# A change to a kernel

A Trainium2 kernel in Tile. Each change is traced through the code before it is run; then its result is given, and at the end why.

## The inputs

From the reference program:

~~~python
D_MODEL = 1024
BATCH = 1
SEQ = 256
DEPTH = 1
CHUNK = 64
LEFT_CHUNKS = 8
BAND = LEFT_CHUNKS + 1
N_HEADS = 16
HEAD_DIM = 64
D_ATTN = N_HEADS * HEAD_DIM
MAX_REL = 128
D_RNN = D_MODEL
N_RG_BLOCKS = 16
RG_BLOCK = D_RNN // N_RG_BLOCKS
CONV_W = 4
RG_C = 8.0
D_FF = ((8 * D_MODEL // 3 + 255) // 256) * 256
IN_COLS = 3 * D_ATTN + 2 * D_RNN + 2 * D_MODEL
EPS = 1e-6
NEG_INF = -1e30
DEPTH_2 = 2
N_A = DEPTH_2 // 2
N_B = DEPTH_2 - N_A
D_FF_2 = ((8 * D_MODEL // 3 + 127) // 128) * 128
FFN_RES_SCALE = 0.5
D_A = 2 * D_MODEL
CHUNK_2 = 128
SGU_GROUPS = 8
SGU_GROUP_DIM = D_A // SGU_GROUPS
SB_HEADS = 16
SB_HEAD_DIM = D_MODEL // SB_HEADS
SB_KV_HEADS = 4
SB_GROUP = SB_HEADS // SB_KV_HEADS
Q_BLOCK = 128
NORM_EPS = 1e-6
LN_EPS = 1e-5
_drawn_inputs = setup_inputs
def setup_inputs(seed=0):
    out = dict(first_inputs(seed))
    for name, value in second_inputs(seed + 1).items():
        if name != "x":
            out[name + "_2"] = value
    return out
def setup_inputs(seed=0):
    import zlib
    import numpy as np
    out = dict(_drawn_inputs(seed))
    spreads = {}
    factors = {'b_merge': 25.842,
     'conv_b': 3.2,
     'b_rg_r': 45.292,
     'b_rg_i': 30.01,
     'ffn_norm_2': 3.855,
     'mix_norm_2': 3.931,
     'a_ln_g_2': 32.289,
     'a_ln_b_2': 32.185,
     'a_b_s_2': 4.838,
     'kv_norm_2': 19.639,
     'final_norm_2': 8.295}
    for name, (base, spread) in spreads.items():
        noise = np.random.default_rng([zlib.crc32(name.encode()), seed]).standard_normal(out[name].shape)
        drawn = base * np.exp(spread * noise) if base else spread * noise
        out[name] = __import__('jax').numpy.asarray(drawn.astype(out[name].dtype))
    for name, factor in factors.items():
        out[name] = (out[name] * factor).astype(out[name].dtype)
    return out
~~~

## The kernel

This version passes the check below. Parts that the changes do not touch are left out, as marked.

~~~python
import numpy as np
import concourse.bacc as bacc
import concourse.bass as bass
import concourse.tile as tile
from concourse import mybir
from concourse.bass_utils import run_bass_kernel_spmd
from concourse.masks import make_identity
F32 = mybir.dt.float32
F32R = mybir.dt.float32r
BF16 = mybir.dt.bfloat16
AF = mybir.ActivationFunctionType
ALU = mybir.AluOpType
AX = mybir.AxisListType.X
PSUM = bass.MemoryType.PSUM
S = 256
D = 1024
# ... lines 17 to 22 left out
def ffn_plan(n):
    w, o = f"{n}_in", f"{n}_out"
    g = [[("K", w, kp, (0, NJ, 1, NJ + 1)) for kp in pair] for pair in ((0, 1), (2, 3))]
    for kind, i in ffn_order():
        if kind == "G":
            g.append([("A", w, i), ("A", w, NJ + i)])
        else:
            g.append([("R", o, 2 * i), ("R", o, 2 * i + 1)])
    return g
def ffn_order():
    seq, j, r = [("G", 2), ("G", 3), ("G", 4), ("R", 0)], 5, 1
    while j < NJ:
        for _ in range(2):
            if j < NJ:
                seq.append(("G", j))
                j += 1
        seq.append(("R", r))
        r += 1
    return seq + [("R", i) for i in range(r, NJ // 2)]
def kplan(w, cts):
    return [[("K", w, kp, cts) for kp in pair] for pair in ((0, 1), (2, 3))]
def aplan(w, cts):
# ... lines 45 to 50 stand in the diff
    g += aplan("w_in", range(48, 56))
    g += aplan("w_in", range(40, 48))
    g += kplan("w_in", (16, 17, 18, 19)) + kplan("w_in", (20, 21, 22, 23))
    g += aplan("w_in", (0, 8)) + rplan("rnn_out", 8)
    for j in range(1, 8):
        g += aplan("w_in", (j, 8 + j))
    g += rplan("attn_out", 8)
    g += kplan("w_o", (0, 1, 2, 3)) + kplan("w_o", (4, 5, 6, 7))
    g += ffn_plan("f0")
    g += ffn_plan("f1")
    for c in range(4):
        g += kplan("a_in", tuple(16 + 4 * c + i for i in range(4)))
    g += aplan("a_in", range(16)) + rplan("a_out", 16)
# ... lines 64 to 70 stand in the diff
PARAMS = [
    ("norm_mix_g", 8), ("conv_w", 32), ("conv_b", 8), ("b_r", 8), ("b_i", 8), ("lam", 8),
    ("b_merge", 16), ("norm_ffn_g", 8), ("final_norm_g", 8), ("ffn_norm", 32), ("mix_norm", 16),
    ("ln_g", 16), ("ln_b", 16), ("kv_norm", 8), ("final_norm", 8),
]
OFF = {}
NPAR = 0
for _n, _c in PARAMS:
    OFF[_n] = NPAR
    NPAR += _c
class Builder:
# ... lines 82 to 88 stand in the diff
        self.hl = {}
# ... lines 90 to 95 stand in the diff
        return self.wkp.tile([128, 2, 256], F32, tag="wk", name="wk")
    def acc(self):
        return self.accp.tile([128, 2, 256], F32, tag="acc", name="acc")
    def load(self, cuts=(0, 2048)):
        g = self.loads
        if g >= len(PLAN):
            return
        self.loads += 1
        t = self.rawp.tile([128, 2048], F32, tag="raw", name="raw")
        for a, b in zip(cuts, cuts[1:]):
            self.nc.sync.dma_start(t[:, a:b], self.dram["w"][g, :, a:b])
        self.raw[g] = t
    def prep(self, pieces=1):
        n = self.preps
        g, c = divmod(n, 2)
        if g >= len(PLAN):
            return
        self.preps += 1
        nc = self.nc
        raw = self.raw[g][:, c * 1024:(c + 1) * 1024]
        h = self.hlp.tile([128, 1024], F32R, tag="h", name="h")
        l = self.hlp.tile([128, 1024], F32R, tag="l", name="l")
        w = 1024 // pieces
        for i in range(pieces):
            s = slice(i * w, (i + 1) * w)
            nc.scalar.activation(h[:, s], raw[:, s], AF.Copy)
            nc.vector.tensor_tensor(l[:, s], raw[:, s], h[:, s].bitcast(F32), op=ALU.subtract)
        self.hl[n] = (h, l)
        if c == 1:
            del self.raw[g]
            if self.loads < g + 1 + NRAW:
                self.load()
    def spawn(self, gen):
        self.gens.append(gen)
    def rounds(self, n=2):
        for _ in range(n):
            keep = []
            for g in self.gens:
                try:
                    next(g)
                    keep.append(g)
                except StopIteration:
                    pass
            self.gens = keep
    def drain(self):
        while self.gens:
            self.rounds(1)
# ... lines 143 to 152 stand in the diff
            self.prep()
    def mm(self, out, lhsT, rhs, start, stop):
        self.nc.tensor.matmul(out, lhsT, rhs, start=start, stop=stop, skip_group_check=True)
    def mm3(self, out, wh, wl, xh, xl, start, stop):
        self.mm(out, wh, xh, start, False)
        self.mm(out, wh, xl, False, False)
        self.mm(out, wl, xh, False, stop)
    def pe_k(self, h, l, kp, xs, outs):
        XH, XL = xs
        order = [(kk, o) for kk in range(2) for o in range(4)]
        if kp == 3:
            order = [(kk, o) for o in range(4) for kk in range(2)]
        for kk, o in order:
            k = 2 * kp + kk
            s = slice(kk * 512 + o * 128, kk * 512 + o * 128 + 128)
            self.mm3(outs[o], h[:, s], l[:, s], XH[:, k, :], XL[:, k, :],
                     start=(k == 0 and o % 2 == 0), stop=(k == 7))
    def pe_a(self, h, l, xs, out, first):
        XH, XL = xs
        for k in range(8):
            s = slice(k * 128, k * 128 + 128)
            self.mm3(out, h[:, s], l[:, s], XH[:, k, :], XL[:, k, :], start=(first and k == 0), stop=(k == 7))
    def pe_r(self, h, l, zh, zl, accs, first, last):
        for o in range(8):
            s = slice(o * 128, o * 128 + 128)
            self.mm3(accs[o // 2][:, o % 2, :], h[:, s], l[:, s], zh, zl,
                     start=(first and o % 2 == 0), stop=last)
    def pe_nat(self, h, l, kp, xs, banks):
        XH, XL = xs
        for kk in range(2):
# ... lines 183 to 213 left out
    def rpow(self, dst, src):
        self.nc.gpsimd.tensor_tensor(dst, src, self.mhalf[:, 0:src.shape[1]], op=ALU.pow)
# ... lines 216 to 222 left out
        self.R, self.rcol = (self.Rkv, self.rckv) if kv else (self.Rt, self.rc)
# ... lines 224 to 226 left out
    def stats_b(self):
        self.bcast_mm(self.st, 1, self.rcol, False)
        self.nc.scalar.activation(self.R, self.st[:, 1, :], AF.Copy)
# ... lines 230 to 232 left out
        self.nc.vector.tensor_tensor(dst, bank, self.Rpair(), op=ALU.mult)
    def hl_split(self, src, zh, zl):
        self.nc.scalar.activation(zh, src, AF.Copy)
        self.nc.vector.tensor_tensor(zl, src, zh.bitcast(F32), op=ALU.subtract)
    def resid(self, p, bank, scale):
        if scale == 1.0:
            self.nc.vector.tensor_tensor(self.X[p], bank, self.X[p], op=ALU.add)
        else:
            self.nc.vector.scalar_tensor_tensor(self.X[p], bank, scale, self.X[p], op0=ALU.mult, op1=ALU.add)
    def setup(self):
        nc, dram = self.nc, self.dram
        self.P = self.sb("par", [128, NPAR])
        self.X = [self.sb(f"x{p}", [128, 2, 256]) for p in range(4)]
        self.XS = (self.sb("xh", [128, 8, 256], F32R), self.sb("xl", [128, 8, 256], F32R))
        self.RR = [self.sb(f"rr{i}", [128, 8, 256], F32R) for i in range(4)]
        self.SA = self.sb("sa", [128, 8 * 259])
        self.SL = {c: self.sb("s" + c, [128, 2048]) for c in "bcdfgh"}
        self.ident = self.sb("ident", [128, 128])
        self.ones = self.sb("ones", [128, 128])
        self.mhalf = self.sb("mhalf", [128, 2])
        self.Rt = self.sb("rt", [128, 256])
        self.R1 = self.sb("r1t", [128, 256])
        self.Rkv = self.sb("rkv", [128, 256])
        self.rckv = self.sb("rckv", [128, 2])
        self.v2 = self.sb("v2", [128, 2])
        self.rc = self.sb("rc", [128, 2])
# ... lines 259 to 267 stand in the diff
        self.load((0, 1024, 2048))
        self.load()
        make_identity(nc, self.ident)
# ... lines 271 to 276 stand in the diff
        return [t[:, i * w:(i + 1) * w].rearrange("p (a b) -> p a b", b=256) for i in range(n)]
    def start_k(self, kinds, outs, mids=None):
        for gi in range(2):
            self.group(kinds, lambda c, h, l, s: self.pe_k(h, l, s[2], self.XS, outs))
    def block1(self):
        nc, dram = self.nc, self.dram
        SA, SL, RR = self.SA, self.SL, self.RR
        g = lambda k: ("norm_mix_g", k)
        for p in range(4):
            self.split_h(p, self.X, g, self.XS)
            self.split_l(p, self.X, g, self.XS)
            self.prep(2 if p == 0 else 1)
        self.squares(self.X, self.sq)
        while self.preps < LA:
            self.prep()
        xr = SA.rearrange("p (a b) -> p a b", b=259)
        nc.gpsimd.memset(xr[:, :, 0:3], 0.0)
        gw = SL["h"].rearrange("p (a b) -> p a b", b=128)
        nc.gpsimd.dma_start(gw, dram["gates"])
        xc = SL["b"].rearrange("p (a b) -> p a b", b=256)
        rt = SL["c"].rearrange("p (a b) -> p a b", b=256)
        it = SL["d"].rearrange("p (a b) -> p a b", b=256)
        gr = SL["f"].rearrange("p (a b) -> p a b", b=256)
        gb = SL["g"].rearrange("p (a b) -> p a b", b=256)
        ga = SL["h"].rearrange("p (a b) -> p a b", b=256)
# ... lines 302 to 307 left out
        def a_group(dst_ev, first=None, hold=False):
            bank = self.wk()
            self.group((w, w), lambda c, h, l, s: self.pe_a(h, l, self.XS, bank[:, c, :], c == 0), mid=first,
                       end=None if hold else lambda: self.spawn(dst_ev(bank)))
# ... lines 312 to 320 left out
            def f(bank):
                self.mulR(dst[:, 2 * p:2 * p + 2, :], bank)
                yield
# ... lines 324 to 331 left out
        for cg in range(2):
            banks = [self.wk(), self.wk()]
# ... lines 334 to 338 left out
            for gi in range(2):
                self.group((("K", "w_in"),) * 2,
                           lambda c, h, l, s: self.pe_nat(h, l, s[2], self.XS, banks),
                           end=(lambda: self.spawn(v_ev())) if gi else None)
        qk = self.carve("b", 0, 2, 512)
        PT = self.carve("b", 1024, 2, 384) + self.carve("d", 1536, 1, 384) + self.carve("f", 1536, 1, 384)
        bias = self.carve("d", 0, 2, 768)
        sS = self.carve("f", 0, 4, 384)
        small = self.sb("att", [128, 4, 8])
        OH, OL = RR[2], RR[3]
        def att(j, bank, s_alloc, t_alloc):
# ... lines 350 to 364 left out
            ss = [sS[(2 * j + h) % 4] for h in range(2)]
# ... lines 366 to 371 left out
            def exps(h):
                nc.scalar.activation(ss[h][:, 0:128], ss[h][:, 0:128], AF.Exp, bias=sm[h][:, 0:1],
                                     accum_out=sm[h][:, 2:3])
                nc.scalar.activation(ss[h][:, 128:384], ss[h][:, 128:384], AF.Exp, bias=sm[h][:, 1:2],
                                     accum_out=sm[h][:, 3:4])
            def norm(h):
                nc.vector.reciprocal(sm[h][:, 4:6], sm[h][:, 2:4])
                nc.vector.tensor_scalar(ss[h][:, 0:128], ss[h][:, 0:128], sm[h][:, 4:5], None, op0=ALU.mult)
                nc.scalar.activation(ss[h][:, 128:384], ss[h][:, 128:384], AF.Copy, scale=sm[h][:, 5:6])
# ... lines 381 to 392 left out
            yield
            yield
            tps = []
            for h in range(2):
                pt = t_alloc().rearrange("p a b -> p (a b)")
                tps.append(pt)
                for c in range(3):
# ... lines 400 to 406 stand in the diff
            for kt in range(2):
                for h in range(2):
                    r = slice(64 * h, 64 * h + 64)
                    hc = slice((2 * j + h) * 64, (2 * j + h) * 64 + 64)
                    self.mm(ob[r, 0, kt * 128:256], V[:, kt, hc], pts[h][:, kt * 256:kt * 128 + 256], kt == 0, kt == 1)
            self.hl_split(ob[:, 0, :], OH[:, j, :], OL[:, j, :])
            yield
        def qk_group(j):
            pool = self.wk if j in (0, 6, 7) else self.acc
            bank = self.wk()
            self.group((w, w), lambda c, h, l, s: self.pe_a(h, l, self.XS, bank[:, c, :], c == 0),
                       end=lambda: self.spawn(att(j, bank, pool, pool)))
        qk_group(0)
        accs = [self.acc() for _ in range(4)]
        for r in range(4):
            self.group((("R", "rnn_out"),) * 2,
                       lambda c, h, l, s: self.pe_r(h, l, RR[0][:, s[2], :], RR[1][:, s[2], :], accs,
# ... lines 424 to 430 stand in the diff
        for j in range(1, 8):
            qk_group(j)
        accs2 = [self.acc() for _ in range(4)]
        MH, ML = RR[0], RR[1]
        for r in range(3):
            self.group((("R", "attn_out"),) * 2,
# ... lines 437 to 443 stand in the diff
            sl = slice(2 * p, 2 * p + 2)
            nc.vector.tensor_tensor(ML[:, sl, :], ga[:, sl, :], MH[:, sl, :].bitcast(F32), op=ALU.subtract)
        self.tail_group("attn_out", (6, 7), lambda k: (OH[:, k, :], OL[:, k, :]), accs2, merge, merge_l)
        self.drain()
        gf = lambda k: ("norm_ffn_g", k)
        for half in range(2):
            b = [self.wk(), self.wk()]
            outs = [b[0][:, 0, :], b[0][:, 1, :], b[1][:, 0, :], b[1][:, 1, :]]
# ... lines 452 to 458 stand in the diff
            for gi in range(2):
                self.group((("K", "w_o"),) * 2,
                           lambda c, h, l, s: self.pe_k(h, l, s[2], (MH, ML), outs),
                           end=fin if gi else None)
        self.squares(self.X, self.sq)
    def carve(self, c, off, n, w):
        return [self.SL[c][:, off + i * w:off + (i + 1) * w] for i in range(n)]
    def lru(self, xr, xc, rt, it, gr, gb, ga, gw):
        nc, P = self.nc, self.par
        SA, SL, RR = self.SA, self.SL, self.RR
        A2 = SA[:, 0:2048]
        def conv(k):
            nc.scalar.activation(xc[:, k, :], xr[:, k, 0:256], AF.Identity, bias=P("conv_b", k), scale=P("conv_w", k))
            for j in range(1, 4):
                nc.vector.scalar_tensor_tensor(xc[:, k, :], xr[:, k, j:j + 256], P("conv_w", 8 * j + k), xc[:, k, :],
                                               op0=ALU.mult, op1=ALU.add)
        def c_const():
            lam = P("lam", 0, 8)
            t = self.sb("lamt", [128, 4, 8])
# ... lines 478 to 480 left out
            nc.scalar.activation(u, u, AF.Exp, scale=-1.0)
            nc.vector.tensor_scalar(q, u, 2.0, None, op0=ALU.add)
# ... lines 483 to 485 left out
            nc.vector.tensor_scalar(u, q, 1.0 / 15, 1.0 / 13, op0=ALU.mult, op1=ALU.add)
            for d in (11, 9, 7, 5, 3, 1):
                nc.vector.tensor_tensor(u, u, q, op=ALU.mult)
                nc.vector.tensor_scalar(u, u, 1.0 / d, None, op0=ALU.add)
            nc.vector.tensor_tensor(u, u, s, op=ALU.mult)
            nc.vector.tensor_scalar(ng, ng, 0.0, None, op0=ALU.max)
            nc.vector.scalar_tensor_tensor(u, u, 2.0, ng, op0=ALU.mult, op1=ALU.add)
# ... lines 493 to 498 stand in the diff
            yield
            yield
        for p in range(4):
            banks = [self.acc(), self.acc()]
            for wi in range(2):
                for f in range(2):
                    self.mm(banks[wi][:, f, :], gw[:, wi * 8 + 2 * p + f, :], xc[:, 2 * p + f, :], f == 0, True)
            if p < 2:
                conv(2 * p + 4)
            yield
            for f in range(2):
                k = 2 * p + f
                nc.scalar.activation(rt[:, k, :], banks[0][:, f, :], AF.Sigmoid, bias=P("b_r", k))
            yield
            if p < 2:
                conv(2 * p + 5)
# ... lines 515 to 524 stand in the diff
            nc.scalar.activation(tt[:, k, :], rt[:, k, :], AF.Tanh, scale=self.c8[:, k:k + 1])
            if k % 2:
                yield
        for k in range(8):
            nc.scalar.activation(aa[:, k, :], rt[:, k, :], AF.Exp, scale=self.nc8[:, k:k + 1])
            if k % 2:
# ... lines 531 to 537 stand in the diff
        for i in range(2):
# ... lines 539 to 545 stand in the diff
            nc.vector.tensor_tensor_scan(hh[:, k, :], aa[:, k, :], it[:, k, :], 0.0, op0=ALU.mult, op1=ALU.add)
            if k % 2:
                sl = slice(k - 1, k + 1)
                nc.scalar.activation(gr[:, sl, :], gr[:, sl, :], AF.Gelu_apprx_tanh)
                yield
        for p in range(4):
            sl = slice(2 * p, 2 * p + 2)
            nc.vector.tensor_tensor(hh[:, sl, :], hh[:, sl, :], gr[:, sl, :], op=ALU.mult)
# ... lines 554 to 574 stand in the diff
                for i, k in enumerate(ks):
                    s = slice(o * 128, o * 128 + 128)
                    zh, zl = zf(k)
                    self.mm3(accs[p][:, o % 2, :], hl[i][0][:, s], hl[i][1][:, s], zh, zl, start=False, stop=(i == 1))
            fin(p)
            if p:
                fin_l(p - 1)
        fin_l(3)
        self.rounds(1)
        self.prep()
        self.prep()
    def ffn(self, n, fin, fin_l, stats=None, nat=False):
        nc = self.nc
        a, r = ("A", f"{n}_in"), ("R", f"{n}_out")
        HH, HL = self.RR[0], self.RR[1]
        tmp = [self.SA[:, i * 512:(i + 1) * 512].rearrange("p (a b) -> p a b", b=256) for i in range(4)]
        def ev(j, bank):
# ... lines 592 to 598 left out
            self.hl_split(t[:, 1, :], HH[:, j % 8, :], HL[:, j % 8, :])
# ... lines 600 to 607 left out
        accs = None
        for kind, i in ffn_order():
            if kind == "G":
# ... lines 611 to 613 left out
                self.group((a, a), lambda c, h, l, s: self.pe_a(h, l, self.XS, bank[:, c, :], c == 0),
                           mid={2: sa, 3: first}.get(i),
                           end=None if i == 2 else lambda: self.spawn(ev(i, bank)))
            elif i < NJ // 2 - 1:
                if accs is None:
                    accs = self.ffn_accs(nat)
                self.group((r, r), lambda c, h, l, s: (self.pe_rn if nat else self.pe_r)(
                    h, l, HH[:, s[2] % 8, :], HL[:, s[2] % 8, :], accs, not nat and s[2] == 0, False))
        zf = lambda k: (HH[:, k % 8, :], HL[:, k % 8, :])
        if nat:
            self.tail_nat(f"{n}_out", (NJ - 2, NJ - 1), zf, accs, fin)
        else:
            self.tail_group(f"{n}_out", (NJ - 2, NJ - 1), zf, accs, lambda p: fin(p, accs[p]), fin_l)
    def ffn_accs(self, nat):
        accs = [self.acc() for _ in range(4)]
        if nat:
            for b in range(4):
                t, cg = divmod(b, 2)
                for i in range(4):
                    k = 4 * cg + i
                    self.mm(accs[b][:, i // 2, (i % 2) * 128:(i % 2) * 128 + 128],
                            self.X[k // 2][:, k % 2, t * 128:(t + 1) * 128], self.ident2, i == 0, False)
        return accs
    def pe_rn(self, h, l, zh, zl, accs, first, last, banks=range(4)):
        for b in banks:
            t, cg = divmod(b, 2)
            out = accs[b].rearrange("p a b -> p (a b)")
            s, ts = slice(cg * 512, cg * 512 + 512), slice(t * 128, t * 128 + 128)
            self.mm(out, zh[:, ts], h[:, s], first, False)
            self.mm(out, zh[:, ts], l[:, s], False, False)
            self.mm(out, zl[:, ts], h[:, s], False, last)
# ... lines 645 to 652 stand in the diff
                self.pe_rn(hl[i][0], hl[i][1], *zf(k), accs, False, i == 1, (b,))
            fin(b, accs[b])
    def boundary(self, scale, g, xs=None):
        xs = xs or self.XS
        def fin(p, bank):
            self.resid(p, bank, scale)
            self.split_h(p, self.X, g, xs)
        def fin_l(p):
            self.split_l(p, self.X, g, xs)
        return fin, fin_l
    def block2(self):
        nc, dram, P = self.nc, self.dram, self.par
        SA, SL, RR = self.SA, self.SL, self.RR
        XG = self.view("c", 4)
        def fin(p, bank):
            self.resid(p, bank, 1.0)
            for f in range(2):
                k = 2 * p + f
                nc.vector.tensor_scalar(XG[p][:, f, :], self.X[p][:, f, :], P("final_norm_g", k), None, op0=ALU.mult)
            self.split_h(p, XG, lambda k: ("ffn_norm", k), self.XS)
        def fin_l(p):
            self.split_l(p, XG, lambda k: ("ffn_norm", k), self.XS)
        self.ffn("f0", fin, fin_l)
# ... lines 676 to 704 left out
        fin, fin_l = self.boundary(0.5, lambda k: ("mix_norm", k))
        self.ffn("f1", fin, fin_l, stats=(sa, sbb))
        self.squares(self.X, self.sq)
        fin, fin_l = self.boundary(1.0, lambda k: ("ffn_norm", 8 + k))
# ... lines 709 to 711 left out
        fin, fin_l = self.boundary(0.5, lambda k: ("ffn_norm", 16 + k))
# ... lines 713 to 723 left out
        fin, fin_l = self.boundary(0.5, lambda k: ("mix_norm", 8 + k))
# ... lines 725 to 729 left out
        def kv_emit(c, h, l, s):
            kp = s[2]
            XH, XL = KX
            for kk in range(2):
                k = 2 * kp + kk
                for o in range(2):
                    sl = slice(kk * 512 + o * 128, kk * 512 + o * 128 + 128)
                    self.mm3(kb[:, o, :], h[:, sl], l[:, sl], XH[:, k, :], XL[:, k, :], k == 0 and o == 0, k == 7)
                sl = slice(kk * 512 + 256, kk * 512 + 512)
                for t in range(2):
                    ts = slice(t * 128, t * 128 + 128)
                    self.mm(vb[:, t, :], XH[:, k, ts], h[:, sl], k == 0 and t == 0, False)
                    self.mm(vb[:, t, :], XH[:, k, ts], l[:, sl], False, False)
                    self.mm(vb[:, t, :], XL[:, k, ts], h[:, sl], False, k == 7)
        for gi in range(2):
            self.group((("K", "kv"),) * 2, kv_emit)
        def kv_ev(R=self.R, rcol=self.rcol):
            nc.vector.tensor_tensor(Kt, kb, R.unsqueeze(1).to_broadcast([128, 2, 256]), op=ALU.mult)
            for t in range(2):
                nc.scalar.activation(Vt[:, t, :], vb[:, t, :], AF.Copy, scale=rcol[:, t:t + 1])
            yield
        self.spawn(kv_ev())
        fin, fin_l = self.boundary(1.0, lambda k: ("ffn_norm", 24 + k))
        self.stick(Kt, Vt, fin, fin_l)
        self.squares(self.X, self.sq)
        self.gfin = SL["c"][:, 0:1024]
        nc.gpsimd.dma_start(self.gfin, dram["gfin"].partition_broadcast(128))
        self.ss = self.sb("ss", [128, 2, 2])
        self.ffn("f4", self.final_bank, None, nat=True)
        assert not self.gens
    def final_bank(self, b, bank):
# ... lines 761 to 780 stand in the diff
        vg = [SL["c"], SL["d"]]
        u = [SL["f"].rearrange("p (a b) -> p a b", b=256), SL["g"].rearrange("p (a b) -> p a b", b=256)]
        e1 = SL["h"].rearrange("p (a b) -> p a b", b=128)
        ws = SA[:, 1024:2048].rearrange("p (g t) -> p g t", t=128)
        tmp = [SA[:, i * 512:(i + 1) * 512].rearrange("p (a b) -> p a b", b=256) for i in range(2)]
        rs = SL["b"][:, 0:1024]
        bs = SL["b"][:, 1024:2048]
        st6 = self.sb("bn6", [128, 2, 4, 6])
        mv = self.sb("mv", [128, 2, 2])
        rstd = self.sb("rstd", [128, 2])
        nc.gpsimd.dma_start(ws, dram["ws"])
        nc.gpsimd.affine_select(out=ws, in_=ws, pattern=[[0, 8], [1, 128]], compare_op=ALU.is_ge, fill=0.0,
                                base=0, channel_multiplier=-1)
        def row_sums():
            nc.gpsimd.dma_start(bs, dram["bs"].partition_broadcast(128))
            wsf = ws.rearrange("p g t -> p (g t)")
            bk = [self.wk().rearrange("p a b -> p (a b)") for _ in range(2)]
            for i in range(2):
                self.mm(bk[i], self.ones, wsf[:, i * 512:(i + 1) * 512], True, True)
            for i in range(2):
                nc.scalar.activation(rs[:, i * 512:(i + 1) * 512], bk[i], AF.Copy)
# ... lines 802 to 808 left out
        def v_ev(banks, cg):
            sl = slice(cg * 512, (cg + 1) * 512)
            for t in range(2):
                nc.scalar.activation(vg[t][:, sl], banks[t].rearrange("p a b -> p (a b)"), AF.Gelu_apprx_tanh,
                                     scale=self.rcol[:, t:t + 1])
# ... lines 814 to 829 left out
        for cg in range(4):
            banks = [self.acc(), self.acc()]
            for gi in range(2):
                def mid():
                    if cg == 0 and gi == 0:
                        return
                    if cg == 1 and gi == 0:
                        self.stats_b()
                        self.spawn(row_sums())
# ... lines 839 to 869 left out
        for p in range(8):
            bank = self.wk()
            def end():
                self.spawn(u_ev(bank, p))
                if p >= 2:
                    self.spawn(mix(p - 2))
            self.group((a, a), lambda c, h, l, s: self.pe_a(h, l, self.XS, bank[:, c, :], c == 0), end=end)
        accs = [self.acc() for _ in range(4)]
        for r in range(7):
            def mid2():
                if r < 2:
                    self.spawn(mix(6 + r))
            self.group((("R", "a_out"),) * 2,
                       lambda c, h, l, s: self.pe_r(h, l, UH[s[2] // 8][:, s[2] % 8, :], UL[s[2] // 8][:, s[2] % 8, :],
                                                    accs, s[2] == 0, False), mid=mid2)
        self.drain()
        self.tail_group("a_out", (14, 15), lambda k: (UH[1][:, k % 8, :], UL[1][:, k % 8, :]), accs,
                        lambda p: fin(p, accs[p]), fin_l)
    def stick(self, Kt, Vt, fin, fin_l):
        nc = self.nc
        SL, RR = self.SL, self.RR
        q = SL["d"].rearrange("p (a b) -> p a b", b=256)
        flat = lambda t: t.rearrange("p a b -> p (a b)")
        two = lambda c: [v.rearrange("p (h c) -> p h c", h=2) for v in self.carve(c, 0, 2, 768)]
        t1, sp, ex = two("f"), two("g"), two("h")
        sh, sl = ([flat(r)[:, i * 1024:(i + 1) * 1024].rearrange("p (h c) -> p h c", h=2) for i in range(2)]
                  for r in RR[2:4])
        OH, OL = RR[0], RR[1]
# ... lines 898 to 907 stand in the diff
                self.mm(z[h][:, 256:384], Kt[r, kp, 128:256], q[r, T, 128:256], False, False)
            for h in range(2):
                self.mm(ends(z[h][:, 0:384], 3), self.identb, mask2, False, False)
# ... lines 911 to 923 stand in the diff
                for h in range(2):
                    self.mm(z[h][:, 0:256].rearrange("p (b t) -> p b t", t=128), self.nones, ends(s[:, h, :], 4),
# ... lines 926 to 940 stand in the diff
        zero = SL["b"][:, 1536:1664]
        nc.gpsimd.memset(zero, 0.0)
        for i in range(2):
# ... lines 944 to 972 stand in the diff
        self.nones = self.sb("nones", [128, 128], F32R)
        self.ident2 = self.sb("ident2", [128, 128])
        t = [self.SL["g"][:, i * 128:(i + 1) * 128] for i in range(2)]
        nc.vector.tensor_scalar(self.ident2, self.ident, 2.0, None, op0=ALU.mult)
        self.identb = self.sb("identb", [128, 128], BF16)
        self.maskb = self.sb("maskb", [128, 128], BF16)
        nc.gpsimd.memset(t[0], -1.0)
# ... lines 980 to 987 left out
def build(tc, dram):
    with tc.manual_schedule(), \
            tc.tile_pool(name="const", bufs=1) as cp, \
            tc.tile_pool(name="raw", bufs=NRAW) as rawp, \
            tc.tile_pool(name="hl", bufs=NB) as hlp, \
            tc.tile_pool(name="accp", bufs=4, space=PSUM) as accp, \
            tc.tile_pool(name="wkp", bufs=4, space=PSUM) as wkp:
        b = Builder(tc, dram, (cp, rawp, hlp, accp, wkp))
# ... lines 996 to 1000 left out
def stick_order():
    cols = []
    for T in range(8):
        kp, t = divmod(T, 4)
# ... lines 1005 to 1020 left out
    for gi, g in enumerate(PLAN):
        for ci, c in enumerate(g):
# ... lines 1023 to 1057 left out
def kernel(**inputs):
# ... lines 1059 to 1070 left out
    dram = {n: nc.dram_tensor(n, a.shape, mybir.dt.from_np(a.dtype), kind="ExternalInput").ap()
            for n, a in arrays.items()}
    dram["out"] = nc.dram_tensor("out", (S, D), F32, kind="ExternalOutput").ap()
# ... lines 1074 to 1077 left out
~~~

## The check

Each version is built for the chip and then run in the instruction-level simulator with its race detector on. The run must end, and the outputs must be finite and agree with the reference within bounds. A version can fail by a data race, a semaphore race, a deadlock, NaN or inf, wrong values, a read of memory that it has not written, or a refusal by the build. The simulator fills memory that was never written with NaN and refuses most reads of bytes that still belong to an earlier tile. Tile gives a tile its slot at its first write; tiles of one tag take their slots in the order in which the code first writes them, while other ready work may be reordered; a deadlock over slots is found when the kernel is built.

## Change 1, to the kernel above

~~~diff
--- before.py
+++ after.py
@@ -45,6 +45,7 @@
     return [[("A", w, cts[i]), ("A", w, cts[i + 1])] for i in range(0, len(cts), 2)]
 def rplan(w, n):
     return [[("R", w, i), ("R", w, i + 1)] for i in range(0, n, 2)]
+O2_ORDER = ((0, 0), (0, 1), (1, 0), (0, 2), (1, 1), (0, 3), (1, 2), (1, 3))
 def make_plan():
     g = kplan("w_in", (24, 25, 26, 27)) + aplan("w_in", range(28, 32))
     g += aplan("w_in", range(32, 40))
@@ -64,7 +65,9 @@
     g += ffn_plan("f2")
     g += ffn_plan("f3")
     g += kplan("kv", (0, 1, 2, 3))
-    g += aplan("q2", range(8)) + rplan("o2", 8)
+    g += aplan("q2", range(8))
+    o = [("K", "o2", kp, tuple(range(4 * half, 4 * half + 4))) for half, kp in O2_ORDER]
+    g += [[o[i], o[i + 1]] for i in range(0, 8, 2)]
     g += ffn_plan("f4")
     return g
 PLAN = make_plan()
@@ -82,7 +85,7 @@
     def __init__(self, tc, dram, pools):
         self.tc, self.nc, self.dram = tc, tc.nc, dram
         self.cp, self.rawp, self.hlp, self.accp, self.wkp = pools
-        self.gi = 0
+        self.ci = 0
         self.preps = 0
         self.loads = 0
         self.raw = {}
@@ -90,6 +93,14 @@
         self.gens = []
         self.R = None
         self.rcol = None
+    @property
+    def gi(self):
+        return self.ci // 2
+    def take(self):
+        h, l = self.hl.pop(self.ci)
+        spec = PLAN[self.ci // 2][self.ci % 2]
+        self.ci += 1
+        return h, l, spec
     def sb(self, name, shape, dt=F32):
         return self.cp.tile(shape, dt, tag=name, name=name)
     def wk(self):
@@ -143,10 +154,8 @@
     def group(self, kinds, emit, mid=None, end=None):
         g = self.gi
         assert tuple(c[0:2] for c in PLAN[g]) == kinds, (g, PLAN[g], kinds)
-        self.gi += 1
         for c, hook in ((0, mid), (1, end)):
-            h, l = self.hl.pop(2 * g + c)
-            emit(c, h, l, PLAN[g][c])
+            emit(c, *self.take())
             if hook:
                 hook()
             self.rounds()
@@ -259,9 +268,11 @@
         self.tiny = self.sb("tiny", [128, 1])
         self.c8 = self.sb("c8", [128, 8])
         self.nc8 = self.sb("nc8", [128, 8])
+        self.half = self.sb("half", [128, 24])
         self.sq = self.view("b", 4)
         nc.scalar.dma_start(self.P, dram["par"])
         nc.sync.dma_start(self.X[0], dram["x"][:, 0:2, :])
+        self.warm_up()
         self.load((0, 512, 1024, 2048))
         for p in range(1, 4):
             nc.scalar.dma_start(self.X[p], dram["x"][:, 2 * p:2 * p + 2, :])
@@ -271,6 +282,14 @@
         nc.gpsimd.memset(self.ones, 1.0)
         nc.gpsimd.memset(self.mhalf, -0.5)
         nc.gpsimd.memset(self.tiny, 2.0 ** -115)
+    def warm_up(self):
+        nc = self.nc
+        nc.vector.memset(self.SL["c"][:, 0:64], 0.0)
+        junk = self.SL["c"][:, 0:64].bitcast(BF16)
+        bank = self.wk()
+        for _ in range(48):
+            self.mm(bank[:, 0, 0:128], junk, junk, True, True)
+        nc.scalar.preload_act_table_set("exp_and_others")
     def view(self, c, n):
         t = self.SL[c]
         w = 2048 // n
@@ -400,7 +419,6 @@
                     self.nc.tensor.transpose(pt[:, c * 128:(c + 1) * 128], ss[h][:, c * 128:(c + 1) * 128], self.ident)
             pts = [PT[(2 * j + h) % 4] for h in range(2)]
             nc.scalar.activation(pts[0], tps[0][:, 0:384], AF.Copy)
-            yield
             nc.vector.tensor_copy(pts[1], tps[1][:, 0:384])
             yield
             ob = self.wk()
@@ -424,7 +442,8 @@
                                                     s[2] == 0, s[2] == 7))
         def yb_ev():
             for p in range(4):
-                nc.vector.tensor_tensor(gb[:, 2 * p:2 * p + 2, :], accs[p], gb[:, 2 * p:2 * p + 2, :], op=ALU.mult)
+                sl = slice(2 * p, 2 * p + 2)
+                nc.vector.scalar_tensor_tensor(gb[:, sl, :], gb[:, sl, :], 1.0, accs[p], op0=ALU.add, op1=ALU.mult)
                 if p % 2:
                     yield
         self.spawn(yb_ev())
@@ -437,7 +456,7 @@
                        lambda c, h, l, s: self.pe_r(h, l, OH[:, s[2], :], OL[:, s[2], :], accs2, s[2] == 0, False))
         def merge(p):
             sl = slice(2 * p, 2 * p + 2)
-            nc.vector.tensor_tensor(ga[:, sl, :], accs2[p], ga[:, sl, :], op=ALU.mult)
+            nc.vector.scalar_tensor_tensor(ga[:, sl, :], ga[:, sl, :], 1.0, accs2[p], op0=ALU.add, op1=ALU.mult)
             nc.vector.tensor_tensor(ga[:, sl, :], ga[:, sl, :], gb[:, sl, :], op=ALU.add)
             nc.scalar.activation(MH[:, sl, :], ga[:, sl, :], AF.Copy)
         def merge_l(p):
@@ -452,7 +471,7 @@
             def fin(b=b, half=half):
                 for i in range(2):
                     p = 2 * half + i
-                    self.resid(p, b[i], 1.0)
+                    self.resid(p, b[i], 0.5)
                     self.split_h(p, self.X, gf, self.XS)
                 for i in range(2):
                     self.split_l(2 * half + i, self.X, gf, self.XS)
@@ -493,6 +512,8 @@
             nc.vector.tensor_scalar(self.c8, u, 8.0, None, op0=ALU.mult)
             nc.vector.tensor_scalar(self.nc8, u, -8.0, None, op0=ALU.mult)
         c_const()
+        nc.vector.tensor_scalar(self.half[:, 0:8], P("b_i", 0, 8), 0.5, None, op0=ALU.mult)
+        nc.vector.tensor_scalar(self.half[:, 8:24], P("b_merge", 0, 16), 0.5, None, op0=ALU.mult)
         yield
         for k in range(4):
             conv(k)
@@ -515,10 +536,10 @@
             yield
             for f in range(2):
                 k = 2 * p + f
-                nc.scalar.activation(it[:, k, :], banks[1][:, f, :], AF.Sigmoid, bias=P("b_i", k))
+                nc.scalar.activation(it[:, k, :], banks[1][:, f, :], AF.Tanh, bias=self.half[:, k:k + 1], scale=0.5)
             yield
             sl = slice(2 * p, 2 * p + 2)
-            nc.vector.tensor_tensor(it[:, sl, :], it[:, sl, :], xc[:, sl, :], op=ALU.mult)
+            nc.vector.scalar_tensor_tensor(it[:, sl, :], it[:, sl, :], 1.0, xc[:, sl, :], op0=ALU.add, op1=ALU.mult)
         yield
         tt, aa = xc, rt
         for k in range(8):
@@ -531,7 +552,7 @@
                 yield
         for i in range(2):
             s = slice(i * 1024, (i + 1) * 1024)
-            nc.vector.tensor_tensor(A2[:, s], SL["c"][:, s], SL["c"][:, s], op=ALU.mult)
+            nc.scalar.activation(A2[:, s], SL["c"][:, s], AF.Square)
             yield
             nc.vector.scalar_tensor_tensor(SL["b"][:, s], A2[:, s], 1.0, SL["b"][:, s], op0=ALU.add, op1=ALU.mult)
             yield
@@ -539,7 +560,7 @@
             s = slice(i * 1024, (i + 1) * 1024)
             nc.scalar.activation(SL["b"][:, s], SL["b"][:, s], AF.Sqrt, bias=self.tiny)
             yield
-            nc.vector.tensor_tensor(SL["d"][:, s], SL["d"][:, s], SL["b"][:, s], op=ALU.mult)
+            nc.vector.scalar_tensor_tensor(SL["d"][:, s], SL["d"][:, s], 0.5, SL["b"][:, s], op0=ALU.mult, op1=ALU.mult)
             yield
         hh = A2.rearrange("p (a b) -> p a b", b=256)
         for k in range(8):
@@ -554,21 +575,16 @@
             yield
             self.hl_split(hh[:, sl, :], RR[0][:, sl, :], RR[1][:, sl, :])
             yield
-        while self.gi < 16:
-            yield
-        for k in range(8):
-            nc.scalar.activation(gb[:, k, :], gb[:, k, :], AF.Sigmoid, bias=P("b_merge", 8 + k))
-            if k % 2:
+        for gates, o in ((gb, 16), (ga, 8)):
+            for k in range(8):
+                nc.scalar.activation(gates[:, k, :], gates[:, k, :], AF.Tanh, bias=self.half[:, o + k:o + k + 1], scale=0.5)
                 yield
-        for k in range(8):
-            nc.scalar.activation(ga[:, k, :], ga[:, k, :], AF.Sigmoid, bias=P("b_merge", k))
-            if k % 2:
-                yield
+                if o == 8:
+                    yield
     def tail_group(self, name, ks, zf, accs, fin, fin_l):
         g = self.gi
         assert [c[:3] for c in PLAN[g]] == [("R", name, k) for k in ks], (PLAN[g], name, ks)
-        hl = [self.hl.pop(2 * g + c) for c in range(2)]
-        self.gi += 1
+        hl = [self.take()[:2] for c in range(2)]
         self.rounds(1)
         for p in range(4):
             for o in (2 * p, 2 * p + 1):
@@ -645,8 +661,7 @@
     def tail_nat(self, name, ks, zf, accs, fin):
         g = self.gi
         assert [c[:3] for c in PLAN[g]] == [("R", name, k) for k in ks]
-        hl = [self.hl.pop(2 * g + c) for c in range(2)]
-        self.gi += 1
+        hl = [self.take()[:2] for c in range(2)]
         self.rounds(1)
         for b in range(4):
             for i, k in enumerate(ks):
@@ -761,20 +776,20 @@
         nc = self.nc
         t, cg = divmod(b, 2)
         flat = bank.rearrange("p a b -> p (a b)")
-        nc.scalar.activation(self.SL["d"][:, b * 512:(b + 1) * 512], flat, AF.Square, accum_out=self.ss[:, t, cg:cg + 1])
+        part = lambda name, c: self.SL[name][:, (2 * t + c) * 512:(2 * t + c + 1) * 512]
+        s0, s1, v, r = self.ss[:, t, 0:1], self.ss[:, t, 1:2], self.v2[:, t:t + 1], self.rc[:, t:t + 1]
+        nc.scalar.activation(part("d", cg), flat, AF.Square, accum_out=s1 if cg else s0)
+        nc.vector.scalar_tensor_tensor(part("f", cg), flat, 0.5, self.gfin[:, cg * 512:(cg + 1) * 512],
+                                       op0=ALU.mult, op1=ALU.mult)
         if cg == 0:
-            self.held = flat
+            nc.vector.tensor_scalar(s0, s0, 0.25 / D, 1e-6, op0=ALU.mult, op1=ALU.add)
             return
-        v = self.v2[:, t:t + 1]
-        nc.vector.tensor_tensor(v, self.ss[:, t, 0:1], self.ss[:, t, 1:2], op=ALU.add)
-        nc.vector.tensor_scalar(v, v, 0.25 / D, 1e-6, op0=ALU.mult, op1=ALU.add)
-        self.rpow(self.rc[:, t:t + 1], v)
-        nc.vector.tensor_scalar(self.rc[:, t:t + 1], self.rc[:, t:t + 1], 0.5, None, op0=ALU.mult)
-        for c, bk in ((0, self.held), (1, flat)):
-            o = self.SL["f"][:, (2 * t + c) * 512:(2 * t + c + 1) * 512]
-            nc.vector.scalar_tensor_tensor(o, bk, self.rc[:, t:t + 1], self.gfin[:, c * 512:(c + 1) * 512],
-                                           op0=ALU.mult, op1=ALU.mult)
-            (nc.sync if c else nc.scalar).dma_start(self.dram["out"][t * 128:(t + 1) * 128, c * 512:(c + 1) * 512], o)
+        nc.vector.tensor_scalar(v, s1, 0.25 / D, s0, op0=ALU.mult, op1=ALU.add)
+        self.rpow(r, v)
+        nc.scalar.activation(part("f", 0), part("f", 0), AF.Copy, scale=r)
+        nc.vector.tensor_scalar(part("f", 1), part("f", 1), r, None, op0=ALU.mult)
+        for c in range(2):
+            nc.sync.dma_start(self.dram["out"][t * 128:(t + 1) * 128, c * 512:(c + 1) * 512], part("f", c))
     def sgu(self, fin, fin_l):
         nc, dram, P = self.nc, self.dram, self.par
         SA, SL, RR = self.SA, self.SL, self.RR
@@ -898,10 +913,12 @@
         a = ("A", "q2")
         mask2 = self.maskb.unsqueeze(1).to_broadcast([128, 2, 128])
         ends = lambda v, w: v.rearrange("p (b t) -> p b t", t=128)[:, 0:w:w - 1, :]
-        def chain(T):
+        rows = [slice(64 * h, 64 * h + 64) for h in range(2)]
+        zs = {}
+        def scores(T):
             kp, i = T // 4, T % 2
-            z = [flat(self.wk()) for _ in range(2)]
-            rows = [slice(64 * h, 64 * h + 64) for h in range(2)]
+            pool = self.acc if T % 3 == 1 else self.wk
+            z = zs[T] = [flat(pool()) for _ in range(2)]
             for h, r in enumerate(rows):
                 self.mm(z[h][:, 0:256], Kt[r, kp, 0:128], q[r, T, :], True, False)
             for h, r in enumerate(rows):
@@ -911,13 +928,15 @@
             for h in range(2):
                 nc.scalar.activation(t1[i][:, h, :], z[h][:, 0:384], AF.Abs)
             nc.scalar.activation(t1[i], t1[i], AF.Exp, scale=-1.0)
-            yield
             nc.scalar.activation(t1[i], t1[i], AF.Ln, bias=1.0)
+        def softplus(T):
+            i, z = T % 2, zs[T]
             for h in range(2):
                 nc.vector.scalar_tensor_tensor(sp[i][:, h, :], z[h][:, 0:384], 0.0, t1[i][:, h, :], op0=ALU.max, op1=ALU.add)
             nc.vector.tensor_copy(sh[i][:, :, 128:512], sp[i])
             nc.vector.tensor_tensor(sl[i][:, :, 128:512], sp[i], sh[i][:, :, 128:512].bitcast(F32), op=ALU.subtract)
-            yield
+        def sums(T):
+            i, z = T % 2, zs[T]
             for n, s in enumerate((sh[i], sl[i])):
                 for h in range(2):
                     self.mm(z[h][:, 0:384], self.ntri, s[:, h, 128:512], False, False)
@@ -926,15 +945,17 @@
                             False, n == 1)
             for h in range(2):
                 nc.scalar.activation(ex[i][:, h, :], z[h][:, 0:384], AF.Exp)
-            yield
-            yield
-            ob = z[0][:, 0:256]
+        def values(T):
+            kp, i = T // 4, T % 2
+            ob = zs[T][0][:, 0:256]
             for kt in range(2):
                 for h, r in enumerate(rows):
                     hc = slice((2 * kp + h) * 64, (2 * kp + h) * 64 + 64)
                     self.mm(ob[r, kt * 128:256], Vt[:, kt, hc], ex[i][:, h, kt * 256:kt * 128 + 256], kt == 0, kt == 1)
-            self.hl_split(ob, OH[:, T, :], OL[:, T, :])
-            yield
+            nc.scalar.activation(OH[:, T, :], ob, AF.Copy)
+        def values_l(T):
+            ob = zs.pop(T)[0][:, 0:256]
+            nc.vector.tensor_tensor(OL[:, T, :], ob, OH[:, T, :].bitcast(F32), op=ALU.subtract)
         def q_ev(bank, p):
             nc.vector.scalar_tensor_tensor(q[:, 2 * p:2 * p + 2, :], bank, 0.125, self.Rpair(), op0=ALU.mult, op1=ALU.mult)
             yield
@@ -944,29 +965,54 @@
             for t in (sh[i], sl[i]):
                 nc.vector.tensor_copy(t[:, :, 0:128], zero.unsqueeze(1).to_broadcast([128, 2, 128]))
         self.stats_a(self.wk)
-        todo = []
-        def launch():
-            if todo:
-                self.spawn(chain(todo.pop(0)))
-        for p in range(4):
-            bank = self.acc()
-            def mid():
-                if p == 0:
-                    self.stats_b()
-                    nc.scalar.preload_act_table_set("natural_log_exp_and_others")
-                launch()
-            def end():
-                self.spawn(q_ev(bank, p))
-                launch()
-                todo.extend((2 * p, 2 * p + 1))
-            self.group((a, a), lambda c, h, l, s: self.pe_a(h, l, self.XS, bank[:, c, :], c == 0), mid=mid, end=end)
-        accs = [self.acc() for _ in range(4)]
-        for r in range(3):
-            self.group((("R", "o2"),) * 2,
-                       lambda c, h, l, s: self.pe_r(h, l, OH[:, s[2], :], OL[:, s[2], :], accs, s[2] == 0, False),
-                       mid=launch, end=launch)
-        self.drain()
-        self.tail_group("o2", (6, 7), lambda k: (OH[:, k, :], OL[:, k, :]), accs, lambda p: fin(p, accs[p]), fin_l)
+        at = lambda f, T: f(T) if 0 <= T < 8 else None
+        ob = [None, None]
+        def work(slot, h, l, spec):
+            if slot < 8:
+                if slot % 2 == 0:
+                    ob[0] = self.acc()
+                out = ob[0][:, slot % 2, :]
+                for half in range(2):
+                    for k in range(4 * half, 4 * half + 4):
+                        s = slice(k * 128, k * 128 + 128)
+                        self.mm3(out, h[:, s], l[:, s], self.XS[0][:, k, :], self.XS[1][:, k, :],
+                                 start=(slot % 2 == 0 and k == 0), stop=(k == 7))
+                    yield
+                return
+            half, kp = O2_ORDER[slot - 8]
+            assert spec[:3] == ("K", "o2", kp)
+            if kp == 0:
+                wo[half] = [self.acc(), self.acc()] if half == 0 else [self.wk(), self.wk()]
+            for kk in range(2):
+                k = 2 * kp + kk
+                for o in range(4):
+                    s = slice(kk * 512 + o * 128, kk * 512 + o * 128 + 128)
+                    self.mm3(wo[half][o // 2][:, o % 2, :], h[:, s], l[:, s], OH[:, k, :], OL[:, k, :],
+                             start=(k == 0 and o % 2 == 0), stop=(k == 7))
+                yield
+        wo = [None, None]
+        for slot in range(16):
+            at(values, slot - 5)
+            w = work(slot, *self.take())
+            next(w)
+            if slot == 0:
+                self.stats_b()
+                nc.scalar.preload_act_table_set("natural_log_exp_and_others")
+            at(sums, slot - 4)
+            self.prep()
+            at(softplus, slot - 3)
+            at(values_l, slot - 5)
+            next(w)
+            at(scores, slot - 2)
+            if slot < 8 and slot % 2:
+                self.spawn(q_ev(ob[0], slot // 2))
+            if slot >= 8 and O2_ORDER[slot - 8][1] == 3:
+                half = O2_ORDER[slot - 8][0]
+                for i in range(2):
+                    fin(2 * half + i, wo[half][i])
+                for i in range(2):
+                    fin_l(2 * half + i)
+            self.rounds()
     def stick_consts(self):
         nc = self.nc
         self.ntri = self.sb("ntri", [128, 128], F32R)
~~~

### Trace

1. Hunks in order.
 - `O2_ORDER`, `make_plan`: "o2" goes from R to K pieces, still four groups.
 - `ci`, `gi` property, `take`: chunk counter replaces group counter.
 - `group`, `tail_group`, `tail_nat`: use `take`.
 - `setup`, `warm_up`: tile `half` [128,24], memset of `SL["c"]`, 48 matmuls into one `wk` bank, a table preload.
 - `att`: one `yield` removed.
 - `yb_ev`, `merge`, `fin`, `lru`: Sigmoid becomes Tanh, with factors 0.5; A2 square moves to ScalarE; the wait on `gi < 16` goes.
 - `final_bank`: early scaling, then a multiply by `r`.
 - `stick`: generator chains become a 16-slot pipeline over tags "acc" and "wk" (four PSUM banks each).

2. Plan and counter. `aplan("q2", range(8))` gives 4 groups, 8 chunks; the `o` list gives 8 more, two per group. `take` reads `PLAN[ci // 2][ci % 2]` and pops `hl[ci]`, the same key as `2 * g + c`. In `group`, `g` is read before the first `take`; `tail_group` and `tail_nat` take two. The count stays whole. The host packing of a "K" piece for "o2" is in lines left out.

3. Gates. sigmoid(x) = 0.5(1 + tanh(x/2)). `it` becomes (1+tanh)·xc, and the 0.5 returns at `SL["d"][:, s], 0.5, SL["b"][:, s]`. `gb` and `ga` carry factor 2 each, both sum into `ga`, and `self.resid(p, b[i], 0.5)` halves after the linear w_o. Bias columns: `half[:, 8:24]` holds b_merge 0..15, so o=16 gives 8+k and o=8 gives k, as before. `half` is written after `c_const()` in the first step of `lru`, before any read. These values hold.

4. Can `lru` reach the gates before `ga` and `gb` are filled? Counting groups: gb is 8-11, ga is 12-15, rnn_out 21-24. From the p loop onward the printed yields come to roughly 40 rounds, at four rounds a group, and conv adds more. The xr columns come from groups 0-3, so the gates fall near group 16 or later, and gb needs 8 rounds before ga is touched. The spawn line is left out, so this is an estimate; no printed line shows an early read. `yb_ev` is spawned after group 24.

5. `warm_up`: 64 fp32 columns seen as BF16 give 128, so `junk` is [128,128]; the memset precedes the read, and the output is 128 columns of one bank, never read. `accs[p]` as the single PSUM input of a VectorE instruction is legal. `final_bank`: s0 = 0.25·s0/D + 1e-6, v = 0.25·s1/D + s0, `part("f")` = 0.5·flat·g, times `r`. This equals the old formula. Both scalars are written before use.

6. `stick` data order. scores(T) is at slot T+2, softplus T+3, sums T+4, values and values_l T+5. q_ev(p) runs in the rounds of slot 2p+1, before scores(2p) at 2p+2. Buffers indexed by T%2: `sh` written at T+3, read at T+4, rewritten at T+5; `ex` written at T+4, read at T+5, rewritten at T+6. Piece (0,2) at slot 11 needs OH/OL 4 and 5, done at slots 9 and 10. Piece (0,3) at slot 13 needs 6 and 7, done at 11 and 12. These orders hold.

7. Tag "acc". First writes: q0 slot 0, q1 slot 2, z(1) pair slot 3, q2 slot 4, q3 slot 6, z(4) pair slot 6, wo[0] pair slot 8, z(7) pair slot 9. z(4) takes the banks of z(1)[1] and q2, last read in slot 5. wo[0] takes those of z(1)[0] and q3, evacuated by slot 7. z(7) takes those of z(4), with `values_l(4)` ahead of it in slot 9. No wait points backward in the code here.

8. Tag "wk". `st` is finished in slot 0; z(0) slot 2, z(2) slot 4, z(3) slot 5, z(5) slot 7, z(6) slot 8, each a pair. z(3) follows values_l(0) in slot 5, z(5) follows values_l(2) in slot 7, z(6) follows values_l(3) in slot 8. Then `wo[half] = ... else [self.wk(), self.wk()]` at slot 10, piece (1,0). The four banks then hold z(5) and z(6). z(6) lives until slot 11. z(5)[1] ends with the exp of slot 9, but z(5)[0] is read by `values_l(5)` in slot 10. One of the two new tiles therefore needs the bank of z(5)[0], and kk=0 writes both (o = 0..3).

9. Is `values_l(5)` ahead of that write? Slot 10 reads: `at(values, slot - 5)`, `next(w)` (first wo[1] matmuls), `at(sums, slot - 4)` for T=6, `self.prep()`, softplus(7), `at(values_l, slot - 5)`. The release comes later in the text, so the question is whether its chain needs the blocked PE.

10. By engine, in written order:
 - PE: values(5), wo[1] kk=0, sums(6), wo[1] kk=1.
 - ScalarE: OH(5) copy, exp of sums(6), the `prep` copy into `h`.
 - VectorE: the `prep` subtract into `l`, softplus(7), values_l(5).
 wo[1] waits for values_l(5). That stands behind the prep subtract, which needs the prep copy, which stands behind exp(6), which needs sums(6), which stands behind wo[1] on PE. f4 is still in the plan, so `prep` does emit work here. The Trainium skill's PSUM page says the ScalarE and VectorE queues are strict FIFO and that matmuls start and complete in program order. Taken in the order written, this is a closed cycle.

11. Could reordering open it? `values_l(5)` itself needs only values(5) and the OH copy. If the builder moved sums(6) ahead of the wo[1] matmul on PE, or values_l(5) ahead of the prep subtract, the bank would come free. The kernel is built under `tc.manual_schedule()`, which suggests the written order is kept; its exact effect is not printed. This is the uncertain point.

12. Other places. `prep()` now comes before the second half of the current chunk's matmuls. If the "hl" ring is exactly full, the ScalarE copy waits for those matmuls, but they depend on no later ScalarE or VectorE work, so no cycle arises. `fin` of half 0 overwrites XS at slot 13, after the last q2 read in slot 7. `self.rounds()` leaves no generator behind.

13. Weighing. Arithmetic, indices and the "acc" banks hold. The one fault found is the fifth live "wk" bank at slot 10, where the release sits on a path that goes back through PE. In written order it is certain on every run and is met when the slots are assigned. The forecast is a deadlock over slots, with doubt left for a scheduler that reorders ready work.

Verdict before the run: it deadlocks (chance of passing: 40 in 100).

### Result

The version deadlocked.

~~~text
DeadlockException: Deadlock detected!
Tile raw_13599 (needed by I-13600, InstDMACopy from kernel.py::117) is waiting for a slot of tag 'raw' (without tag= or offset=, a tile's tag is its name) of pool 'raw' (bufs=3); all of that tag's slots are held by raw_13227, raw_13350, raw_13475.
Tile wk_13572 (needed by I-13579, InstMatmult from kernel.py::164) is waiting for a slot of tag 'wk' (without tag= or offset=, a tile's tag is its name) of pool 'wkp' (bufs=4); all of that tag's slots are held by wk_13429, wk_13494, wk_13495, wk_13571.
If the tiles on a line above must be live at the same time, raise bufs= for their tag or give some of them another tag.
  line 1120, in kernel: with tile.TileContext(nc) as tc:
~~~

## Trying a fix

Step 10 found this. `wk_13571` and waiting `wk_13572` fit `wo[1]`, `wk_13494` and `wk_13495` fit z(6), and `wk_13429` is likely `z[0]` of z(5), held for `values_l(5)`. The `raw_13599` wait likely follows from stalled `prep()` work. A repair must issue `values_l` before `next(w)`.

~~~diff
--- before.py
+++ after.py
@@ -994,4 +994,5 @@
         for slot in range(16):
             at(values, slot - 5)
+            at(values_l, slot - 5)
             w = work(slot, *self.take())
             next(w)
@@ -1002,5 +1003,4 @@
             self.prep()
             at(softplus, slot - 3)
-            at(values_l, slot - 5)
             next(w)
             at(scores, slot - 2)
~~~

`values_l(5)` now needs only `values(5)` and the OH copy, both ahead of `wo[1]` on their engines, so the last reader of z(5) no longer waits behind `prep()` or `sums(6)`. Bank counts stay at four per tag, and the acc releases only come earlier. What remains is a fault hidden so far: the early gates in `lru`, the left-out packing of "o2", or the `h` and `l` ring, since `prep()` precedes the second half of a chunk. Chance of passing: 85 in 100.

The patched version passed the check.

The patched version passed, so the message's deadlock is gone and none hid behind it; it was not run on a chip. The patch cures the fault and keeps the pipeline. It gives up the chance for VectorE to do the `prep` subtract and `softplus` ahead of `values_l`. "A repair must issue `values_l` before `next(w)`" is too strong: by written order, ahead of `self.prep()` would also free the bank, untested. The numbers in the message fit the tiles that the try named: between `wk_13572` and I-13579 there is room for exactly the six matmuls into `wo[1][0]`, so I-13579 is the first write of `wo[1][1]`. Counting the printed instructions back from `wk_13494` gives `wk_13429` as `z[0]` of z(5), and counting on from I-13579 gives I-13600 as the load inside slot 10's `self.prep()`.

## Why change 1 failed

The deciding rule, that a tile waits at its first write for a release, comes from the message. That written order per engine is kept is read from `tc.manual_schedule()`, whose exact effect is not printed; the message and the passing patch fit it. Before the change, the "o2" sums took four "acc" tiles and the chains took the "wk" tiles, so the output product never competed with the scores for a bank.

On a chip. The build stops while the instructions are being ordered, so no program exists and nothing reaches a chip.

The trace in hindsight. Steps 8 to 10 decided it, and they hold.

Step 11 was a guess about `tc.manual_schedule()`; the result settles that no reordering opened this cycle. Step 10's claim that `prep` emits work there is supported by the raw wait, a line the trace did not foresee. Steps 2, 4 and 12 rested partly on left-out lines (host packing, the spawn of `lru`, the size of "hl"); the patched version shares those lines and passed. The trace named no second fault.

To carry over. Where code first writes a new tile, count the live tiles of its tag at that line. If no slot is free and the written order is kept, as under `tc.manual_schedule()`, follow the missing release through every engine's written order to see whether it sits behind the very instruction that waits.
